# A change to a kernel

A Trainium2 kernel in raw Bass. Each change is traced through the code before it is run; then its result is given, and at the end why.

## The inputs

From the reference program:

~~~python
D_MODEL = 1024
BATCH = 1
SEQ = 1024
DEPTH = 1
GRID_W = 64
CTX_LEN = 256
HEAD_DIM = 64
DIFF_HEADS = 4
DIFF_V_DIM = 2 * HEAD_DIM
GQA_HEADS = 8
GQA_KV_HEADS = 2
MIX_WIDTH = DIFF_HEADS * DIFF_V_DIM + GQA_HEADS * HEAD_DIM
IN_SIZES = (DIFF_HEADS * 2 * HEAD_DIM, DIFF_HEADS * 2 * HEAD_DIM, DIFF_HEADS * DIFF_V_DIM,
            GQA_HEADS * HEAD_DIM, GQA_KV_HEADS * HEAD_DIM, GQA_KV_HEADS * HEAD_DIM)
IN_WIDTH = sum(IN_SIZES)
ROPE_THETA = 10000.0
Q_BLOCK = 128
N_EXPERTS = 64
N_GROUPS = 8
TOPK_GROUPS = 4
TOP_K = 8
EXPERT_DIM = 256
SHARED_DIM = 256
ROUTED_SCALE = 2.5
EXPERT_BLOCK = 256
N_MOD = 6
EPS = 1e-6
kernel_name = "hybrid_diffattn_gqa_moe_dit_block"
_drawn_inputs = setup_inputs
def setup_inputs(seed: int = 0) -> dict:
    key = jax.random.key(seed)
    ks = jax.random.split(key, 32)
    f32 = jnp.float32
    def nrm(k, shape, scale):
        return jax.random.normal(k, shape, f32) * scale
    def gain(k, shape):
        return 1.0 + 0.1 * jax.random.normal(k, shape, f32)
    L, D = DEPTH, D_MODEL
    return {
        "x": nrm(ks[0], (BATCH, SEQ, D), 1.0),
        "c": nrm(ks[1], (BATCH, D), 1.0),
        "ctx": nrm(ks[2], (BATCH, CTX_LEN, D), 1.0),
        "c_ctx": nrm(ks[3], (D,), 1.0),
        "w_mod": nrm(ks[4], (L, D, N_MOD * D), D ** -0.5),
        "b_mod": nrm(ks[5], (L, N_MOD * D), 0.02),
        "g_pre_mix": gain(ks[6], (L, D)),
        "g_post_mix": gain(ks[7], (L, D)),
        "w_in": nrm(ks[8], (L, D, IN_WIDTH), D ** -0.5),
        "q_norm_g": gain(ks[9], (L, HEAD_DIM)),
        "k_norm_g": gain(ks[10], (L, HEAD_DIM)),
        "lambda_q1": nrm(ks[11], (L, HEAD_DIM), 0.1),
        "lambda_k1": nrm(ks[12], (L, HEAD_DIM), 0.1),
        "lambda_q2": nrm(ks[13], (L, HEAD_DIM), 0.1),
        "lambda_k2": nrm(ks[14], (L, HEAD_DIM), 0.1),
        "subln_g": gain(ks[15], (L, DIFF_V_DIM)),
        "w_out": nrm(ks[16], (L, MIX_WIDTH, D), MIX_WIDTH ** -0.5),
        "g_pre_ffn": gain(ks[17], (L, D)),
        "g_post_ffn": gain(ks[18], (L, D)),
        "w_router": nrm(ks[19], (L, D, N_EXPERTS), D ** -0.5),
        "router_bias": nrm(ks[20], (L, N_EXPERTS), 0.01),
        "w_exp_gate": nrm(ks[21], (L, N_EXPERTS, D, EXPERT_DIM), D ** -0.5),
        "w_exp_up": nrm(ks[22], (L, N_EXPERTS, D, EXPERT_DIM), D ** -0.5),
        "w_exp_down": nrm(ks[23], (L, N_EXPERTS, EXPERT_DIM, D), EXPERT_DIM ** -0.5),
        "w_sh_gate": nrm(ks[24], (L, D, SHARED_DIM), D ** -0.5),
        "w_sh_up": nrm(ks[25], (L, D, SHARED_DIM), D ** -0.5),
        "w_sh_down": nrm(ks[26], (L, SHARED_DIM, D), SHARED_DIM ** -0.5),
    }
def setup_inputs(seed=0):
    import zlib
    import numpy as np
    out = dict(_drawn_inputs(seed))
    spreads = {}
    factors = {}
    for name, (base, spread) in spreads.items():
        noise = np.random.default_rng([zlib.crc32(name.encode()), seed]).standard_normal(out[name].shape)
        drawn = base * np.exp(spread * noise) if base else spread * noise
        out[name] = __import__('jax').numpy.asarray(drawn.astype(out[name].dtype))
    for name, factor in factors.items():
        out[name] = (out[name] * factor).astype(out[name].dtype)
    return out
~~~

## The kernel

This version passes the check below. Parts that the changes do not touch are left out, as marked.

~~~python
import math
from contextlib import ExitStack
import numpy as np
import concourse.bass as bass
from concourse import mybir
F32 = mybir.dt.float32
F32R = mybir.dt.float32r
BF16 = mybir.dt.bfloat16
I32 = mybir.dt.int32
U32 = mybir.dt.uint32
ALU = mybir.AluOpType
ACT = mybir.ActivationFunctionType
AX = mybir.AxisListType
P = 128
D = 1024
KD = D // P
SEQ, CTX = 1024, 256
NT, NC = SEQ // P, CTX // P
KT_N = NT + NC
KEYS = SEQ + CTX
HD = 64
DH, GH, GKV = 4, 8, 2
NP = 8
NH = 2 * NP
QKW = 1664
# ... lines 26 to 28 left out
E, FE = 64, 256
NG, TOPG, TOPK = 8, 4, 8
GRID_W = 64
ROUTED_SCALE = 2.5
LAM_INIT = 0.8 - 0.6 * math.exp(-0.3 * 0)
EPS = 1e-6
BIG = 1e30
DIFF_V = 2 * HD
# ... lines 37 to 39 left out
SCALE = HD ** -0.5
class Build:
    def __init__(self, nc):
        self.nc = nc
    def sb(self, st, name, shape, dt=F32):
        return st.enter_context(self.nc.sbuf_tensor(name, shape, dt))
    def pb(self, st, name, shape, dt=F32):
        return st.enter_context(self.nc.psum_tensor(name, shape, dt))
    def sem(self, st, name):
        return st.enter_context(self.nc.semaphore(name))
def chain(eng, s, start=0):
    n = [0]
    def step(ins):
        n[0] += 1
        ins.then_inc(s, 1)
        eng.wait_ge(s, start + n[0])
    step.n = n
    return step
A1, B1, A1C, B1C = range(4)
A2, B2, G1, G2 = range(4)
# ... lines 60 to 66 stand in the diff
    with ExitStack() as ph:
        ring = b.sb(ph, "w_mod_ring", [P, SL, KD, SW])
        cs = b.sb(ph, "c_cols", [P, 2, KD])
        sg = b.sb(ph, "c_sig", [P, 2, KD])
        silu = b.sb(ph, "c_silu", [P, KD, 2])
        mrow = b.sb(ph, "mod_row", [2, 6, D])
        brow = b.sb(ph, "b_mod_row", [2, 6 * D])
        grow = b.sb(ph, "gain_row", [2, 4, D])
        lamv = b.sb(ph, "lambda_vecs", [P, 4, HD])
# ... lines 76 to 78 left out
        s_c = b.sem(ph, "c_loaded")
        s_small = b.sem(ph, "small_loaded")
        s_slab = [b.sem(ph, f"slab_loaded{u}") for u in range(SL)]
        s_exp = b.sem(ph, "m_exp")
# ... lines 83 to 89 left out
        s_dve = b.sem(ph, "m_dve")
# ... lines 91 to 95 left out
        def _(pool):
# ... lines 97 to 99 left out
        def _(sp):
# ... lines 101 to 138 left out
        def _(dve):
# ... lines 140 to 153 left out
            def bias(first, last):
                with dve.Fori(first, last) as i:
                    for u in range(SL):
                        dve.wait_ge(s_prod, i * SL + u + 1)
                        at = i * (SL * SW) + u * SW
# ... lines 159 to 161 left out
            nc.vector.scalar_tensor_tensor(mrow[:, 1], mrow[:, 1], 1.0, grow[:, 0], ALU.add, ALU.mult).then_inc(s_rows, 1)
# ... lines 163 to 165 left out
            nc.vector.tensor_tensor(mrow[:, 5], mrow[:, 5], grow[:, 3], ALU.mult).then_inc(s_rows, 1)
        @block.tensor
        def _(pe):
            pe.wait_ge(s_silu, 1)
            with pe.Fori(0, NS // SL) as i:
                for u in range(SL):
                    pe.wait_ge(s_slab[u], i * 16 + 16)
                    if u == 0:
                        with pe.If(i > 0):
                            pe.wait_ge(s_row, i * SL)
                            pe.nop()
# ... lines 177 to 183 stand in the diff
        kT = b.sb(ph, "kT", [P, 5, KEYS])
        xt = [b.sb(ph, f"x_tile{u}", [P, D]) for u in range(2)]
        hT = [b.sb(ph, f"hT{u}", [P, KD, P]) for u in range(2)]
        qk = b.sb(ph, "qk_rows", [P, QKW])
        t1 = b.sb(ph, "rope_a", [P, QKW])
        t2 = b.sb(ph, "rope_b", [P, QKW])
        rt = [b.sb(ph, f"rope_table{u}", [P, 2, HD]) for u in range(2)]
        junk = b.sb(ph, "square_out", [P, D], BF16)
# ... lines 192 to 196 left out
        psT = b.pb(ph, "ps_transpose", [P, 3, 512])
# ... lines 198 to 214 left out
        s_dve = b.sem(ph, "p_dve")
# ... lines 216 to 229 left out
        def _(sp):
            for u in range(2):
                sp.dma_start(xt[u][:], xa[u * P:(u + 1) * P, :]).then_inc(s_x[u], 16)
# ... lines 233 to 239 stand in the diff
                    sp.dma_start(qT_d[ds(i * 2 + u, 1), :, :, h].rearrange("o p j n -> (o p) j n"),
                                 qTs[h * HD:(h + 1) * HD]).then_inc(s_qd, 16)
            def turn(i, first=False):
                for u in range(2):
                    sp.wait_ge(s_T, i * NGR + (HG[u] + 2))
                    sp.dma_start(xt[u][:], xa[ds(i * (2 * P) + (2 + u) * P, P), :]).then_inc(s_x[u], 16)
                    if not first:
                        store(i - 1, u)
                for u in range(2):
                    sp.wait_ge(s_rope, i * 2 + (u + 1))
                    sp.dma_start(rt[u][:], rope[ds(i * (2 * P) + (2 + u) * P, P)]).then_inc(s_rt[u], 16)
# ... lines 251 to 254 left out
            for t in (TURNS - 2, TURNS - 1):
                for u in range(2):
                    store(t, u)
                cols = slice(0, done) if t == TURNS - 2 else slice(done, KEYS)
# ... lines 259 to 262 left out
        def _(act):
# ... lines 264 to 349 left out
        def _(dve):
            HEAD, STEPS = 3, 2 * (1 + 6 + 1)
# ... lines 352 to 357 left out
            def rotary(step, u, i):
# ... lines 359 to 367 left out
                for at, nh, gain, hs in normed:
                    X = qk[:, at:at + nh * HD].rearrange("p (h d) -> p h d", d=HD)
                    J = t2[:, at:at + nh * HD].rearrange("p (h d) -> p h d", d=HD)
# ... lines 371 to 412 left out
        def _(pe):
# ... lines 414 to 451 left out
            pe.wait_ge(s_win, KD * 16)
            turn(0, True)
            with pe.Fori(1, TURNS) as i:
                turn(i)
            t_qk(TURNS - 1, 0)
            t_qk(TURNS - 1, 1)
# ... lines 458 to 713 stand in the diff
        w_o = b.sb(ph, "w_out_sb", [P, KD, D])
        w_r = b.sb(ph, "w_router_sb", [P, KD, E])
        w_g = b.sb(ph, "w_shared_gu", [P, KD, 2 * FE])
        w_d = b.sb(ph, "w_shared_down", [P, 2, D])
        bias = b.sb(ph, "router_bias_row", [P, E])
        ot = [b.sb(ph, f"o_in{u}", [P, D]) for u in range(2)]
        xr = [b.sb(ph, f"x_in{u}", [P, D]) for u in range(2)]
        oT = [b.sb(ph, f"oT{u}", [P, KD, P]) for u in range(2)]
# ... lines 722 to 730 left out
        ms = b.sb(ph, "mean_squares", [P, 2, 8])
# ... lines 732 to 735 left out
        psT = b.pb(ph, "ps_t", [P, 2, 512])
# ... lines 737 to 739 left out
        S = {n: b.sem(ph, "r_" + n) for n in (
            "weights", "T", "Te", "proj", "sqP", "rs1", "x1", "sqX", "rs2", "h2", "logit", "expR", "gu", "expG",
            "act", "down", "yout", "routed", "h2_stored", "y_stored", "dve", "pool", "hold", "carry", "const")}
        s_o = [b.sem(ph, f"o_loaded{u}") for u in range(2)]
# ... lines 744 to 748 left out
        NW = 5
        @block.sync
        def _(sp):
# ... lines 752 to 757 stand in the diff
            with sp.Fori(0, TURNS - 1) as i:
                for u in range(2):
                    sp.wait_ge(S["T"], i * GR + (GO[u] + 2))
                    sp.dma_start(ot[u][:], o_d[ds(i * (2 * P) + (2 + u) * P, P), :]).then_inc(s_o[u], 16)
                    sp.wait_ge(S["x1"], i * 2 + (u + 1))
                    sp.dma_start(xr[u][:], a["tokens"][ds(i * (2 * P) + (CTX + (2 + u) * P), P), :]).then_inc(s_xr[u], 16)
            sp.wait_ge(S["const"], 48)
        @block.gpsimd
        def _(pool):
            with pool.Fori(0, TURNS) as i:
                for u in range(2):
                    m = ms[:, u]
                    pool.wait_ge(S["sqP"], i * 4 + (2 * u + 2))
                    nc.gpsimd.tensor_tensor(m[:, 2:3], m[:, 0:1], m[:, 1:2], ALU.add).then_inc(S["pool"], 1)
# ... lines 772 to 790 left out
        def _(act):
            for h in range(2):
                cols = slice(h * 512, (h + 1) * 512)
# ... lines 794 to 816 left out
                def exps(u):
                    act.wait_ge(S["logit"], i * 2 + (u + 1))
                    act.activation(sc[:, u], psR[:, 0:E], ACT.Exp, scale=-1.0).then_inc(S["expR"], 1)
                    act.wait_ge(S["gu"], i * 2 + (u + 1))
                    act.activation(ga[u][:], psG[:, 0:FE], ACT.Exp, scale=-1.0).then_inc(S["expG"], 1)
# ... lines 822 to 843 left out
        def _(dve):
# ... lines 845 to 849 left out
            with dve.Fori(0, TURNS) as i:
# ... lines 851 to 857 left out
                    nc.vector.tensor_tensor(X, tmp[:], xr[u][:], ALU.add).then_inc(S["x1"], 1)
# ... lines 859 to 871 left out
                def route(u):
# ... lines 873 to 903 left out
                    EN = entry[:, ds(i * 2 + u, 1)].rearrange("p o e c -> p (o e) c")
# ... lines 905 to 982 left out
        s_dve = b.sem(ph, "t_dve")
# ... lines 984 to 1081 left out
        S = {n: b.sem(ph, "e_" + n) for n in (
            "oh", "pieces", "piecesout", "tok", "xT", "hT", "gu", "exp", "act", "aTp",
            "aH", "aL", "dh", "dl", "dn", "y0", "y1", "target", "scat", "scatok", "landed", "dve", "carry", "zeroed")}
# ... lines 1085 to 1308 left out
def final(b, a, rows, mhalf, x1, y_d, out):
    nc = b.nc
    with ExitStack() as ph:
        yt = b.sb(ph, "y_tiles", [P, NT, D])
        junk = b.sb(ph, "f_square", [P, 2, D], BF16)
        ms = b.sb(ph, "f_mean", [P, 3, NT])
# ... lines 1315 to 1318 left out
        s_o = b.sem(ph, "f_out")
        s_dve = b.sem(ph, "f_dve")
# ... lines 1321 to 1323 left out
        def _(sp):
# ... lines 1325 to 1331 left out
        def _(act):
# ... lines 1333 to 1338 left out
        def _(pool):
# ... lines 1340 to 1345 left out
        def _(dve):
            step = chain(dve, s_dve)
            for t in range(NT):
                dve.wait_ge(s_rs, t + 1)
                step(nc.vector.scalar_tensor_tensor(yt[:, t], yt[:, t], ms[:, 2, t:t + 1], rows[:, G2], ALU.mult, ALU.mult))
                nc.vector.tensor_tensor(yt[:, t], yt[:, t], x1[:, t], ALU.add).then_inc(s_o, 1)
def ds(start, size):
    return bass.ds(start, size)
def program(nc, a, out):
    b = Build(nc)
    qT_d = nc.dram_tensor("qT_scratch", [KT_N, HD, NP, 2, P], F32).ap()
    kT_d = nc.dram_tensor("kT_scratch", [5, P, KEYS], F32).ap()
    mod_d = nc.dram_tensor("mod_scratch", [2, 6, D], F32).ap()
    o_d = nc.dram_tensor("o_scratch", [SEQ, D], F32).ap()
    h2_d = nc.dram_tensor("h2_scratch", [SEQ, D], F32).ap()
# ... lines 1361 to 1367 stand in the diff
        s_rows2 = b.sem(top, "later_rows_loaded")
        with ExitStack() as kv:
# ... lines 1370 to 1386 stand in the diff
        experts(b, a, ident, part, count, entry, rank, tab, h2_d, y_d)
        final(b, a, rows, mhalf, x1, y_d, out)
def rope_table():
    n = HD // 4
    inv = np.float32(10000.0) ** (-np.arange(n, dtype=np.float32) / np.float32(n))
    row = np.repeat(np.arange(SEQ // GRID_W), GRID_W).astype(np.float32)[:, None] * inv
    col = np.tile(np.arange(GRID_W), SEQ // GRID_W).astype(np.float32)[:, None] * inv
    t = np.zeros((KEYS, 2, HD), np.float32)
# ... lines 1395 to 1419 left out
~~~

## The check

Each version is built for the chip and then run in the instruction-level simulator with its race detector on. The run must end, and the outputs must be finite and agree with the reference within bounds. A version can fail by a data race, a semaphore race, a deadlock, NaN or inf, wrong values, a read of memory that it has not written, or a refusal by the build. The simulator fills memory that was never written with NaN and refuses most reads of bytes that still belong to an earlier tile.

## Change 1, to the kernel above

~~~diff
--- before.py
+++ after.py
@@ -60,7 +60,7 @@
 def spread(eng, mod_d, dst, table, s_):
     for r, (who, src) in enumerate(table):
         eng.dma_start(dst[:, r], mod_d[who:who + 1, src, :].broadcast_to([P, D])).then_inc(s_, 16)
-def modulation(b, a, ident, rows1, rows, nlam, mhalf, w_in, s_win, mod_d):
+def modulation(b, a, ident, rows1, nlam, mhalf, w_in, s_win, mod_d):
     nc = b.nc
     SL, SW = 4, 256
     NS = 6 * D // SW
@@ -177,7 +177,7 @@
                     for k in range(KD):
                         last = nc.tensor.matmul(ps[0:2, u, 0:SW], silu[:, k], ring[:, u, k], start=(k == 0), stop=(k == KD - 1))
                     last.then_inc(s_prod, 1)
-def projections(b, a, ident, rows, later_rows, s_rows2, mod_d, mhalf, w_in, s_win, vv, qT_d, kT_d):
+def projections(b, a, ident, rows, mhalf, w_in, s_win, vv, qT_d, kT_d):
     nc = b.nc
     TURNS = KT_N // 2
     with ExitStack() as ph:
@@ -233,7 +233,6 @@
                 sp.dma_start(rt[u][:], rope[u * P:(u + 1) * P]).then_inc(s_rt[u], 16)
             sp.dma_start(gq[:], a["q_norm_g"].broadcast_to([P, HD])).then_inc(s_gain, 16)
             sp.dma_start(gk[:], a["k_norm_g"].broadcast_to([P, HD])).then_inc(s_gain, 16)
-            spread(sp, mod_d, later_rows, [(0, 4), (0, 3), (0, 2), (0, 5)], s_rows2)
             def store(i, u):
                 sp.wait_ge(s_Te, first_qk(i, u) + 4)
                 for h in range(2):
@@ -458,256 +457,432 @@
 def attention(b, a, ident, nlam, mhalf, vv, qT_d, kT_d, o_d):
     nc = b.nc
     NKH = 10
-    KORDER = [8, 9, 0, 1, 2, 3, 4, 5, 6, 7]
-    NAD = 4
-    CW = [(0, 512), (512, 512), (1024, 256)]
-    def pair(k):
-        return (k // 2 + DH) % NP
+    QB = 4
+    KEEP = 4
+    units = []
+    for qb in range(SEQ // (QB * P)):
+        units += [("d", qb, p) for p in range(DH)]
+        units += [("g", qb * QB + t, h) for t in range(QB) for h in range(GKV)]
+    NU = len(units)
+    def n_steps(u):
+        return 4 if units[u][0] == "d" else 2
+    first = [sum(n_steps(v) for v in range(u)) for u in range(NU + 1)]
+    NS = first[NU]
+    n_low = [sum(KT_N for v in range(u) if units[v][0] == "g") for u in range(NU + 1)]
+    n_diff = [sum(1 for v in range(u) if units[v][0] == "d") for u in range(NU + 1)]
+    n_mix = [sum(4 for v in range(u) if units[v][0] == "d") for u in range(NU + 1)]
+    MID = {"d": {1: 1, 3: 2, 6: 3}, "g": {4: 1}}
+    def kv_head(u, row):
+        kind, _, p = units[u]
+        return 2 * p + row if kind == "d" else 2 * DH + p
+    def q_cols(u, i, row):
+        at = row * 512 + i * P if units[u][0] == "d" else (2 * i + row) * P
+        return slice(at, at + P)
+    def q_width(u):
+        return 1024 if units[u][0] == "d" else 512
+    def slots(u, i):
+        return (i, None) if units[u][0] == "d" else (2 * i, 2 * i + 1)
     with ExitStack() as ph:
-        qd = b.sb(ph, "q_twice", [P, 2, NP * P])
-        q2 = b.sb(ph, "q_high_low", [P, 2, NP * P], F32R)
-        ks = b.sb(ph, "k_twice", [P, 3, KEYS])
-        kh = b.sb(ph, "k_high", [P, NKH, KEYS], F32R)
-        kl = b.sb(ph, "k_low", [P, NKH, KEYS], F32R)
-        pr = b.sb(ph, "probs", [P, 2, KEYS])
-        pT = b.sb(ph, "probsT", [P, 2, KT_N, P])
-        mx = b.sb(ph, "chunk_max", [P, 4, 4])
-        nb = b.sb(ph, "neg_max", [P, 4])
-        sm = b.sb(ph, "chunk_sum", [P, 4, 4])
-        rs = b.sb(ph, "row_scale", [P, 8])
-        o1 = b.sb(ph, "o_first", [P, DIFF_V])
-        o2 = b.sb(ph, "o_diff", [P, DIFF_V])
-        oj = b.sb(ph, "o_square", [P, DIFF_V])
-        ob = b.sb(ph, "o_tile", [P, D])
+        qd = b.sb(ph, "q_twice", [P, 1024])
+        qh = b.sb(ph, "q_high", [P, 2, 1024], F32R)
+        ql = b.sb(ph, "q_low", [P, 2, 1024], F32R)
+        ks = b.sb(ph, "k_twice", [P, 2, KEYS])
+        k2 = b.sb(ph, "k_high_low", [P, NKH, KEYS], F32R)
+        vg = b.sb(ph, "v_high_low", [P, KT_N, GKV, 2, HD], F32R)
+        pr = b.sb(ph, "probs", [P, 2, 4, KEYS])
+        pb = b.sb(ph, "probs_second", [P, 2, KEYS])
+        pd = b.sb(ph, "probsT", [P, KEEP, 512])
+        pg = b.sb(ph, "probsT_high_low", [P, KEEP, 2, 512], F32R)
+        oT = b.sb(ph, "oT_head", [P, 512])
+        ow = b.sb(ph, "o_head", [P, 4, P])
+        oq = b.sb(ph, "o_square", [P, 4, P])
+        ob = b.sb(ph, "o_tile", [P, 2, 512])
         sg = b.sb(ph, "sub_gain", [P, DIFF_V])
-        psS = b.pb(ph, "ps_scores", [P, 3, 512])
-        psP = b.pb(ph, "ps_probsT", [P, 3, 512])
-        psO = b.pb(ph, "ps_out", [P, 2, 512])
-        s_q = [b.sem(ph, f"qT_loaded{h}") for h in range(2)]
-        s_qh = [b.sem(ph, f"q_high_ready{h}") for h in range(2)]
-        s_ql = [b.sem(ph, f"q_low_ready{h}") for h in range(2)]
-        s_ka = [b.sem(ph, f"k_loaded{h}") for h in range(NAD)]
-        s_ks = [b.sem(ph, f"k_last_loaded{h}") for h in range(NKH - NAD)]
+        id2 = b.sb(ph, "ident_twice", [P, HD])
+        nm = b.sb(ph, "neg_max", [P, 2, 4])
+        sm = b.sb(ph, "row_sum", [P, 3, 4, 2])
+        cs = b.sb(ph, "second_scale", [P, 2, 2])
+        rs = b.sb(ph, "row_scale", [P, 4])
+        ms = b.sb(ph, "o_mean", [P, 3, 4])
+        psS = b.pb(ph, "ps_scores", [P, 5, 512])
+        psT = b.pb(ph, "ps_probsT", [P, 2, 512])
+        psO = b.pb(ph, "ps_out", [P, 512])
+        s_q = b.sem(ph, "q_loaded")
+        s_qh = b.sem(ph, "q_high_ready")
+        s_ql = b.sem(ph, "q_low_ready")
+        s_k = [b.sem(ph, f"k_loaded{j}") for j in range(2)]
         s_kh = b.sem(ph, "k_high_ready")
         s_kl = b.sem(ph, "k_low_ready")
-        s_kph = b.sem(ph, "k_high_by_pool")
-        s_kpl = b.sem(ph, "k_low_by_pool")
+        s_vh = b.sem(ph, "v_high_ready")
+        s_vl = b.sem(ph, "v_low_ready")
         s_g = b.sem(ph, "sub_gain_loaded")
-        s_qk = b.sem(ph, "scores_chunk")
-        s_nb = b.sem(ph, "neg_max_ready")
-        s_exp = b.sem(ph, "probs_chunk")
-        s_tp = b.sem(ph, "probsT_chunk")
-        s_pta = b.sem(ph, "probsT_by_act")
-        s_ptd = b.sem(ph, "probsT_by_dve")
+        s_id = b.sem(ph, "ident_twice_ready")
+        s_sa = b.sem(ph, "scores_first")
+        s_sb = b.sem(ph, "scores_second")
+        s_ma = b.sem(ph, "max_first")
+        s_m2 = b.sem(ph, "middle_bank_read")
+        s_mb = b.sem(ph, "max_second")
+        s_ea = b.sem(ph, "probs_first")
+        s_eb = b.sem(ph, "probs_second")
+        s_c = b.sem(ph, "second_scale_ready")
+        s_cs = b.sem(ph, "second_scaled")
+        s_mix = b.sem(ph, "probs_mixed")
+        s_tr = b.sem(ph, "probsT_done")
+        s_ev = b.sem(ph, "probsT_out")
+        s_lo = b.sem(ph, "probsT_low_out")
         s_pv = b.sem(ph, "pv_done")
+        s_oT = b.sem(ph, "oT_out")
+        s_ob = b.sem(ph, "o_back")
         s_of = b.sem(ph, "o_bank_read")
         s_ov = b.sem(ph, "o_mean_square")
         s_or = b.sem(ph, "o_rstd")
-        s_ob = b.sem(ph, "o_part")
-        s_od = b.sem(ph, "o_stored")
-        s_obfree = b.sem(ph, "o_tile_free")
-        s_carry = b.sem(ph, "a_carry")
+        s_o = b.sem(ph, "o_ready")
+        s_od = [b.sem(ph, f"o_stored{j}") for j in range(2)]
         s_dve = b.sem(ph, "a_dve")
         block = ph.enter_context(nc.Block())
-        C3 = 3 * NH
-        HALF = NP // 2
-        def k_slot(n):
-            return ks[:, (n - 4) % 3] if n >= 4 else (pr if n < 2 else pT[:].rearrange("p a t n -> p a (t n)"))[:, n % 2]
-        def q_high(act, t, h):
-            act.wait_ge(s_q[h], t * 32 + 32)
-            act.activation(q2[:, h], qd[:, h], ACT.Copy).then_inc(s_qh[h], 1)
-        def q_low(dve, t, h):
-            dve.wait_ge(s_qh[h], t + 1)
-            nc.vector.tensor_tensor(q2[HD:P, h], qd[HD:P, h], q2[HD:P, h].bitcast(F32), ALU.subtract).then_inc(s_ql[h], 1)
+        S = psS[:].rearrange("p b n -> p (b n)")
         @block.sync
         def _(sp):
-            sp.dma_start(sg[:], a["subln_g"].broadcast_to([P, DIFF_V])).then_inc(s_g, 16)
-            def load_q(tile, h):
+            def load_k(hd):
+                if hd >= 2:
+                    sp.wait_ge(s_kl, hd - 1)
                 for r in range(2):
-                    sp.dma_start(qd[r * HD:(r + 1) * HD, h].rearrange("p (j a n) -> p j a n", j=HALF, a=2),
-                                 qT_d[ds(tile, 1), :, (1 - h) * HALF:(2 - h) * HALF].rearrange("o p j a n -> (o p) j a n")).then_inc(s_q[h], 16)
-            def load_k(n):
-                p, h = divmod(KORDER[n], 2)
+                    sp.dma_start(ks[r * HD:(r + 1) * HD, hd % 2],
+                                 kT_d[hd // 2, (hd % 2) * HD:(hd % 2 + 1) * HD, :]).then_inc(s_k[hd % 2], 16)
+            def load_q(u):
+                kind, t, p = units[u]
+                if u >= 1:
+                    sp.wait_ge(s_ql, u)
                 for r in range(2):
                     rr = slice(r * HD, (r + 1) * HD)
-                    s_ = s_ka[n] if n < NAD else s_ks[n - NAD]
-                    sp.dma_start(k_slot(n)[rr], kT_d[p, h * HD:(h + 1) * HD, :]).then_inc(s_, 16)
+                    if kind == "d":
+                        for c in range(2):
+                            sp.dma_start(qd[rr, c * 512:(c + 1) * 512].rearrange("p (t n) -> p t n", n=P),
+                                         qT_d[NC + t * QB:NC + (t + 1) * QB, :, p, c].rearrange("t p n -> p t n")).then_inc(s_q, 16)
+                    else:
+                        sp.dma_start(qd[rr, 0:512].rearrange("p (j n) -> p j n", n=P),
+                                     qT_d[NC + t, :, DH:NP, p]).then_inc(s_q, 16)
+            def store(u):
+                kind, t, p = units[u]
+                sp.wait_ge(s_o, u + 1)
+                if kind == "d":
+                    sp.dma_start(o_d[t * QB * P:(t + 1) * QB * P, p * DIFF_V:(p + 1) * DIFF_V].rearrange("(t p) n -> p t n", p=P),
+                                 ob[:, u % 2].rearrange("p (t n) -> p t n", n=P)).then_inc(s_od[u % 2], 16)
+                else:
+                    sp.dma_start(o_d[t * P:(t + 1) * P, 512 + p * 256:512 + (p + 1) * 256], ob[:, u % 2, 0:256]).then_inc(s_od[u % 2], 16)
+            sp.dma_start(sg[:], a["subln_g"].broadcast_to([P, DIFF_V])).then_inc(s_g, 16)
             load_k(0)
-            load_q(NC, 0)
-            for n in range(1, NAD + 3):
-                load_k(n)
-            load_q(NC, 1)
-            for n in range(NAD + 3, NKH):
-                sp.wait_ge(s_kpl, n - NAD - 2)
-                load_k(n)
-            with sp.Fori(0, NT - 1) as i:
-                for h in range(2):
-                    sp.wait_ge(s_ql[h], i + 1)
-                    sp.sem_inc(s_carry, 1)
-                    load_q(i + (NC + 1), h)
-            sp.wait_ge(s_ql[0], NT)
-            load_q(NC, 0)
+            load_q(0)
+            load_k(1)
+            load_q(1)
+            for hd in range(2, NKH):
+                load_k(hd)
+                if hd == 7:
+                    load_q(2)
+            for u in range(NU):
+                if 0 < u < NU - 2:
+                    load_q(u + 2)
+                if u >= 1:
+                    store(u - 1)
+            store(NU - 1)
+            sp.wait_ge(s_od[0], ((NU + 1) // 2) * 16)
+            sp.wait_ge(s_od[1], (NU // 2) * 16)
+        n_qdma = [sum(4 if units[v][0] == "d" else 2 for v in range(u)) for u in range(NU + 1)]
+        def rstd(pool, u):
+            pool.wait_ge(s_ov, n_diff[u] + 1)
+            nc.gpsimd.tensor_tensor(ms[:, 2], ms[:, 1], mhalf[:, 0:4], ALU.pow).then_inc(s_or, 1)
         @block.gpsimd
         def _(pool):
-            pool.sem_inc(s_obfree, 1)
-            for n in range(NAD, NKH):
-                hd = KORDER[n]
-                pool.wait_ge(s_ks[n - NAD], 32)
-                nc.gpsimd.tensor_copy(kh[:, hd], k_slot(n)).then_inc(s_kph, 1)
-                pool.wait_ge(s_kph, n - NAD + 1)
-                nc.gpsimd.tensor_tensor(kl[:, hd], k_slot(n), kh[:, hd].bitcast(F32), ALU.subtract).then_inc(s_kpl, 1)
-            with pool.Fori(0, NT) as i:
-                for p in range(DH):
-                    pool.wait_ge(s_ov, i * DH + (p + 1))
-                    nc.gpsimd.tensor_tensor(rs[:, 5:6], rs[:, 3:4], mhalf[:, 0:1], ALU.pow).then_inc(s_or, 1)
-                pool.wait_ge(s_ob, i * DH + DH)
-                pool.wait_ge(s_of, i * NH + (NH + 2))
-                pool.sem_inc(s_carry, 1)
-                pool.dma_start(o_d[ds(i * P, P), :], ob[:]).then_inc(s_od, 16)
-                pool.wait_ge(s_od, i * 16 + 16)
-                pool.sem_inc(s_obfree, 1)
+            def mix(u, i):
+                s, n = first[u] + i, n_mix[u] + i
+                B = pb[:, s % 2]
+                A = pr[:, u % 2, i]
+                pool.wait_ge(s_c, n + 1)
+                nc.gpsimd.tensor_scalar(B, B, cs[:, n % 2, 1:2], None, ALU.mult).then_inc(s_cs, 1)
+                pool.wait_ge(s_cs, n + 1)
+                nc.gpsimd.tensor_tensor(A, A, B, ALU.add).then_inc(s_mix, 1)
+            def rstd(u):
+                pool.wait_ge(s_ov, n_diff[u] + 1)
+                nc.gpsimd.tensor_tensor(ms[:, 2], ms[:, 1], mhalf[:, 0:4], ALU.pow).then_inc(s_or, 1)
+            for i in range(4):
+                mix(0, i)
+            for u in range(1, NU + 1):
+                if u >= 2 and units[u - 2][0] == "d":
+                    rstd(u - 2)
+                if u < NU and units[u][0] == "d":
+                    for i in range(4):
+                        mix(u, i)
+            if units[NU - 1][0] == "d":
+                rstd(NU - 1)
         @block.scalar
         def _(act):
-            act.sem_inc(s_exp, 3)
-            for n in range(NAD):
-                act.wait_ge(s_ka[n], 32)
-                act.activation(kh[:, KORDER[n]], k_slot(n), ACT.Copy).then_inc(s_kh, 1)
-                if n == 0:
-                    q_high(act, 0, 0)
-            def exps(i, k):
-                act.wait_ge(s_nb, i * NH + (k + 1))
-                for j, (o, w) in enumerate(CW):
-                    act.activation(pr[:, k % 2, o:o + w], psS[:, j, 0:w], ACT.Exp, bias=nb[:, k % 4:k % 4 + 1],
-                                   scale=SCALE, accum_out=sm[:, k % 4, j:j + 1]).then_inc(s_exp, 1)
-            exps(0, 0)
-            with act.Fori(0, NT) as i:
-                for k in range(NH):
-                    for j in (0, 2):
-                        o, w = CW[j]
-                        act.wait_ge(s_tp, i * C3 + (3 * k + j + 1))
-                        act.activation(pT[:, k % 2, o // P:(o + w) // P], psP[:, j, 0:w].rearrange("p (t n) -> p t n", n=P),
-                                       ACT.Copy).then_inc(s_pta, 1)
-                    exps(i, k + 1)
-                    if k == 2:
-                        q_high(act, i, 1)
-                    if k == 10:
-                        act.wait_ge(s_qk, i * C3 + C3 // 2)
-                        q_high(act, i + 1, 0)
+            def k_high(hd):
+                act.wait_ge(s_k[hd % 2], (hd // 2 + 1) * 32)
+                act.activation(k2[:, hd], ks[:, hd % 2], ACT.Copy).then_inc(s_kh, 1)
+            def q_high(u):
+                act.wait_ge(s_q, n_qdma[u + 1] * 16)
+                if u >= 2:
+                    act.wait_ge(s_sb, first[u - 1])
+                w = q_width(u)
+                act.activation(qh[:, u % 2, 0:w], qd[:, 0:w], ACT.Copy, scale=SCALE).then_inc(s_qh, 1)
+            def exp_a(u, i):
+                s, (x, _) = first[u] + i, slots(u, i)
+                act.wait_ge(s_ma, s + 1)
+                act.wait_ge(s_m2, s + 1)
+                if u >= 2:
+                    act.wait_ge(s_tr, (u - 1) * KT_N)
+                act.activation(pr[:, u % 2, x], S[:, 0:KEYS], ACT.Exp, bias=nm[:, s % 2, 0:1],
+                               accum_out=sm[:, u % 3, x, 0:1]).then_inc(s_ea, 1)
+            def exp_b(u, i):
+                s, (x, y) = first[u] + i, slots(u, i)
+                act.wait_ge(s_mb, s + 1)
+                if y is None:
+                    if n_mix[u] + i >= 2:
+                        act.wait_ge(s_mix, n_mix[u] + i - 1)
+                    dst, acc = pb[:, s % 2], sm[:, u % 3, x, 1:2]
+                else:
+                    dst, acc = pr[:, u % 2, y], sm[:, u % 3, y, 0:1]
+                act.activation(dst, S[:, KEYS:2 * KEYS], ACT.Exp, bias=nm[:, s % 2, 1:2], accum_out=acc).then_inc(s_eb, 1)
+            def out_p(u, kt):
+                g = u * KT_N + kt
+                act.wait_ge(s_tr, g + 1)
+                if g >= KEEP:
+                    act.wait_ge(s_pv, g - KEEP + 1)
+                dst = pd[:, g % KEEP] if units[u][0] == "d" else pg[:, g % KEEP, 0]
+                act.activation(dst, psT[:, g % 2], ACT.Copy).then_inc(s_ev, 1)
+            def out_o(u):
+                act.wait_ge(s_pv, (u + 1) * KT_N)
+                if u >= 1:
+                    act.wait_ge(s_ob, u)
+                act.activation(oT[:], psO[:], ACT.Copy).then_inc(s_oT, 1)
+            for hd in range(2):
+                k_high(hd)
+                if hd == 0:
+                    q_high(0)
+            late = list(range(2, NKH))
+            for i in range(n_steps(0)):
+                exp_a(0, i)
+                k_high(late.pop(0))
+                exp_b(0, i)
+                if i == 0:
+                    q_high(1)
+            act.activation(vg[:, :, :, 0], vv[:, :, 512:640].rearrange("p t (h d) -> p t h d", d=HD), ACT.Copy).then_inc(s_vh, 1)
+            for u in range(NU):
+                nxt = n_steps(u + 1) if u + 1 < NU else 0
+                mid = MID[units[u + 1][0]] if u + 1 < NU else {}
+                pend = []
+                if u + 1 < NU:
+                    pend = [(u + 1, 0)]
+                for kt in range(KT_N):
+                    out_p(u, kt)
+                    if kt == 0 and pend:
+                        exp_a(*pend[0])
+                    if kt == 1 and pend:
+                        exp_b(*pend[0])
+                        pend = []
+                    if kt == 4 and u + 2 < NU:
+                        q_high(u + 2)
+                    if kt >= 1 and kt - 1 in mid:
+                        exp_a(u + 1, mid[kt - 1])
+                    if kt >= 2 and kt - 2 in mid:
+                        exp_b(u + 1, mid[kt - 2])
+                    if late and kt in (2, 5):
+                        k_high(late.pop(0))
+                out_o(u)
         @block.vector
         def _(dve):
-            dve.sem_inc(s_of, 2)
+            step = chain(dve, s_dve)
             dve.wait_ge(s_g, 16)
-            first = chain(dve, s_dve)
-            first(nc.vector.tensor_scalar_mul(sg[:], sg[:], 1.0 - LAM_INIT))
-            for n in range(NAD):
-                hd = KORDER[n]
-                dve.wait_ge(s_kh, n + 1)
-                nc.vector.tensor_tensor(kl[:, hd], k_slot(n), kh[:, hd].bitcast(F32), ALU.subtract).then_inc(s_kl, 1)
-                if n == 0:
-                    q_low(dve, 0, 0)
-            STEPS = NH * 3 + DH * (2 + 3) + GH * 2
-            def maxes(step, i, k):
-                for j, (o, w) in enumerate(CW):
-                    dve.wait_ge(s_qk, i * C3 + (3 * k + j + 1))
-                    ins = nc.vector.reduce_max(mx[:, k % 4, j:j + 1], psS[:, j, 0:w], AX.X)
-                    if j == 1:
-                        step(ins)
-                step(ins)
-                step(nc.vector.reduce_max(mx[:, k % 4, 3:4], mx[:, k % 4, 0:3], AX.X))
-                nc.vector.tensor_scalar_mul(nb[:, k % 4:k % 4 + 1], mx[:, k % 4, 3:4], -SCALE).then_inc(s_nb, 1)
-            maxes(first, 0, 0)
-            with dve.Fori(0, NT) as i:
-                step = chain(dve, s_dve, i * STEPS + 4)
-                def finish(k):
-                    p, h = pair(k), k % 2
-                    dve.wait_ge(s_pv, i * NH + (k + 1))
-                    r = rs[:, 0:1]
-                    step(nc.vector.reduce_sum(r, sm[:, k % 4, 0:3], AX.X))
-                    step(nc.vector.reciprocal(rs[:, 1:2], r))
-                    r = rs[:, 1:2]
-                    if p < DH and h == 0:
-                        nc.vector.tensor_scalar_mul(o1[:], psO[:, k % 2, 0:DIFF_V], r).then_inc(s_of, 1)
-                    elif p < DH:
-                        step(nc.vector.tensor_tensor(rs[:, 2:3], r, nlam[:], ALU.mult))
-                        dve.wait_ge(s_of, i * NH + (k + 2))
-                        nc.vector.scalar_tensor_tensor(o2[:], psO[:, k % 2, 0:DIFF_V], rs[:, 2:3], o1[:], ALU.mult, ALU.add).then_inc(s_of, 1)
-                        dve.wait_ge(s_of, i * NH + (k + 3))
-                        nc.vector.tensor_tensor_reduce(out=oj[:], in0=o2[:], in1=o2[:], scale=1.0 / DIFF_V, scalar=EPS,
-                                                       op0=ALU.mult, op1=ALU.add, accum_out=rs[:, 3:4]).then_inc(s_ov, 1)
-                        dve.wait_ge(s_or, i * DH + (p + 1))
-                        nc.vector.scalar_tensor_tensor(ob[:, p * DIFF_V:(p + 1) * DIFF_V], o2[:], rs[:, 5:6], sg[:],
-                                                       ALU.mult, ALU.mult).then_inc(s_ob, 1)
-                    else:
-                        j = p - DH
-                        at = 512 + (j + 4 * h) * HD
-                        nc.vector.tensor_scalar_mul(ob[:, at:at + HD], psO[:, k % 2, 0:HD], r).then_inc(s_of, 1)
-                for k in range(NH):
-                    maxes(step, i, k + 1)
-                    o, w = CW[1]
-                    dve.wait_ge(s_tp, i * C3 + (3 * k + 2))
-                    nc.vector.tensor_copy(pT[:, k % 2, o // P:(o + w) // P], psP[:, 1, 0:w].rearrange("p (t n) -> p t n", n=P)).then_inc(s_ptd, 1)
-                    if k == 2:
-                        dve.wait_ge(s_obfree, i + 1)
-                    if k >= 2:
-                        finish(k - 2)
-                    if k == 3:
-                        q_low(dve, i, 1)
-                    if k == 11:
-                        q_low(dve, i + 1, 0)
-                finish(NH - 2)
-                finish(NH - 1)
-                assert step.n[0] == STEPS, step.n[0]
+            step(nc.vector.tensor_scalar_mul(sg[:], sg[:], 1.0 - LAM_INIT))
+            nc.vector.tensor_tensor(id2[:], ident[:, 0:HD], ident[:, HD:P], ALU.add).then_inc(s_id, 1)
+            def k_low(hd):
+                dve.wait_ge(s_kh, hd + 1)
+                nc.vector.tensor_tensor(k2[HD:P, hd], ks[HD:P, hd % 2], k2[HD:P, hd].bitcast(F32), ALU.subtract).then_inc(s_kl, 1)
+            def q_low(u):
+                dve.wait_ge(s_qh, u + 1)
+                w = q_width(u)
+                nc.vector.scalar_tensor_tensor(ql[:, u % 2, 0:w], qd[:, 0:w], SCALE, qh[:, u % 2, 0:w].bitcast(F32),
+                                               ALU.mult, ALU.subtract).then_inc(s_ql, 1)
+            def max_a(s):
+                dve.wait_ge(s_sa, s + 1)
+                if s >= 2:
+                    dve.wait_ge(s_ea, s - 1)
+                nc.vector.tensor_reduce(nm[:, s % 2, 0:1], S[:, 0:KEYS], AX.X, ALU.max, negate=True).then_inc(s_ma, 1)
+                nc.vector.tensor_reduce(nm[:, s % 2, 2:3], S[:, KEYS:1536], AX.X, ALU.max, negate=True).then_inc(s_m2, 1)
+            def max_b(s):
+                dve.wait_ge(s_sb, s + 1)
+                if s >= 2:
+                    dve.wait_ge(s_eb, s - 1)
+                step(nc.vector.tensor_reduce(nm[:, s % 2, 3:4], S[:, 1536:2 * KEYS], AX.X, ALU.max, negate=True))
+                dve.wait_ge(s_m2, s + 1)
+                nc.vector.tensor_tensor(nm[:, s % 2, 1:2], nm[:, s % 2, 2:3], nm[:, s % 2, 3:4], ALU.min).then_inc(s_mb, 1)
+            def second_scale(u, i):
+                if units[u][0] != "d":
+                    return
+                s, n = first[u] + i, n_mix[u] + i
+                dve.wait_ge(s_ea, s + 1)
+                dve.wait_ge(s_eb, s + 1)
+                step(nc.vector.reciprocal(cs[:, n % 2, 0:1], sm[:, u % 3, i, 1:2]))
+                if n >= 2:
+                    dve.wait_ge(s_cs, n - 1)
+                nc.vector.scalar_tensor_tensor(cs[:, n % 2, 1:2], sm[:, u % 3, i, 0:1], nlam[:, 0:1], cs[:, n % 2, 0:1],
+                                               ALU.mult, ALU.mult).then_inc(s_c, 1)
+            def low_p(u, kt):
+                if units[u][0] != "g":
+                    return
+                g = u * KT_N + kt
+                dve.wait_ge(s_ev, g + 1)
+                nc.vector.tensor_tensor(pg[:, g % KEEP, 1], psT[:, g % 2], pg[:, g % KEEP, 0].bitcast(F32), ALU.subtract).then_inc(s_lo, 1)
+            def finish(u):
+                dve.wait_ge(s_ob, u + 1)
+                if u >= 2:
+                    dve.wait_ge(s_od[u % 2], (u // 2) * 16)
+                step(nc.vector.reciprocal(rs[:], sm[:, u % 3, :, 0]))
+                if units[u][0] == "d":
+                    nc.vector.tensor_tensor(ow[:], psO[:].rearrange("p (t n) -> p t n", n=P),
+                                            rs[:].unsqueeze(2).broadcast_to([P, 4, P]), ALU.mult).then_inc(s_of, 1)
+                    dve.wait_ge(s_of, u + 1)
+                    step(nc.vector.tensor_tensor(oq[:], ow[:], ow[:], ALU.mult))
+                    step(nc.vector.tensor_reduce(ms[:, 0], oq[:], AX.X, ALU.add))
+                    nc.vector.tensor_scalar(ms[:, 1], ms[:, 0], 1.0 / DIFF_V, EPS, ALU.mult, ALU.add).then_inc(s_ov, 1)
+                else:
+                    nc.vector.tensor_tensor(ob[:, u % 2, 0:256].rearrange("p (j d) -> p j d", d=HD),
+                                            psO[:, 0:256].rearrange("p (j d) -> p j d", d=HD),
+                                            rs[:].unsqueeze(2).broadcast_to([P, 4, HD]), ALU.mult).then_inc(s_of, 1)
+                    dve.wait_ge(s_of, u + 1)
+                    dve.sem_inc(s_o, 1)
+            def finish_norm(u):
+                if units[u][0] != "d":
+                    return
+                dve.wait_ge(s_or, n_diff[u] + 1)
+                step(nc.vector.tensor_tensor(ow[:], ow[:], ms[:, 2].unsqueeze(2).broadcast_to([P, 4, P]), ALU.mult))
+                nc.vector.tensor_tensor(ob[:, u % 2].rearrange("p (t n) -> p t n", n=P), ow[:],
+                                        sg[:].unsqueeze(1).broadcast_to([P, 4, P]), ALU.mult).then_inc(s_o, 1)
+            late = list(range(2, NKH))
+            k_low(0)
+            q_low(0)
+            k_low(1)
+            for i in range(n_steps(0)):
+                max_a(i)
+                max_b(i)
+                k_low(late.pop(0))
+                second_scale(0, i)
+                if i == 0:
+                    q_low(1)
+            dve.wait_ge(s_vh, 1)
+            nc.vector.tensor_tensor(vg[:, :, :, 1], vv[:, :, 512:640].rearrange("p t (h d) -> p t h d", d=HD),
+                                    vg[:, :, :, 0].bitcast(F32), ALU.subtract).then_inc(s_vl, 1)
+            for u in range(NU):
+                mid = MID[units[u + 1][0]] if u + 1 < NU else {}
+                if u + 1 < NU:
+                    max_a(first[u + 1])
+                for kt in range(KT_N):
+                    if kt == 0 and u + 1 < NU:
+                        max_b(first[u + 1])
+                    low_p(u, kt)
+                    if kt == 1 and u >= 1:
+                        finish(u - 1)
+                    if kt == 2:
+                        if u + 1 < NU:
+                            second_scale(u + 1, 0)
+                        if late:
+                            k_low(late.pop(0))
+                    if kt == 5 and late:
+                        k_low(late.pop(0))
+                    if kt == 4 and u >= 1:
+                        finish_norm(u - 1)
+                    if kt == 5 and u + 2 < NU:
+                        q_low(u + 2)
+                    if kt in mid:
+                        max_a(first[u + 1] + mid[kt])
+                    if kt >= 1 and kt - 1 in mid:
+                        max_b(first[u + 1] + mid[kt - 1])
+                    if kt >= 3 and kt - 3 in mid:
+                        second_scale(u + 1, mid[kt - 3])
+            finish(NU - 1)
+            finish_norm(NU - 1)
         @block.tensor
         def _(pe):
-            def qk_(i, k):
-                p, h = pair(k), k % 2
-                hd = min(p, 4) * 2 + h
-                if k % 8 == 0:
-                    pe.wait_ge(s_ql[(k // 8) % 2], i + (k // NH + 1))
-                n = KORDER.index(hd)
-                if n < NAD:
-                    pe.wait_ge(s_kl, n + 1)
+            def qk(u, i):
+                s = first[u] + i
+                if i == 0:
+                    pe.wait_ge(s_ql, u + 1)
+                pe.wait_ge(s_kl, kv_head(u, 1) + 1)
+                if s >= 1:
+                    pe.wait_ge(s_ea, s)
+                for row, at, key, w in ((0, 0, 0, 512), (0, 512, 512, 512), (0, 1024, 1024, 256), (1, 1280, 0, 256),
+                                        (1, 1536, 256, 512), (1, 2048, 768, 512)):
+                    if at == 1024 and s >= 1:
+                        pe.wait_ge(s_eb, s)
+                    cols = q_cols(u, i, row)
+                    for part in (qh, ql):
+                        last = nc.tensor.matmul(S[:, at:at + w], part[:, u % 2, cols], k2[:, kv_head(u, row), key:key + w],
+                                                start=(part is qh), stop=(part is ql))
+                    if at == 1280:
+                        last.then_inc(s_sa, 1)
+                last.then_inc(s_sb, 1)
+            def tr(u, kt):
+                g = u * KT_N + kt
+                if g >= 2:
+                    v = (g - 2) // KT_N
+                    if units[v][0] == "g":
+                        pe.wait_ge(s_lo, n_low[v] + (g - 2) % KT_N + 1)
+                    else:
+                        pe.wait_ge(s_ev, g - 1)
+                for j in range(4):
+                    if kt == 0:
+                        if units[u][0] == "d":
+                            pe.wait_ge(s_mix, n_mix[u] + j + 1)
+                        else:
+                            pe.wait_ge(s_ea, first[u] + j // 2 + 1)
+                            pe.wait_ge(s_eb, first[u] + j // 2 + 1)
+                    last = nc.tensor.transpose(psT[:, g % 2, j * P:(j + 1) * P], pr[:, u % 2, j, kt * P:(kt + 1) * P], ident[:])
+                last.then_inc(s_tr, 1)
+            def pv(u, kt):
+                g = u * KT_N + kt
+                pe.wait_ge(s_ev, g + 1)
+                if kt == 0 and u >= 1:
+                    pe.wait_ge(s_of, u)
+                if units[u][0] == "d":
+                    p = units[u][2]
+                    last = nc.tensor.matmul(psO[:], vv[:, kt, p * DIFF_V:(p + 1) * DIFF_V], pd[:, g % KEEP],
+                                            start=(kt == 0), stop=(kt == KT_N - 1))
                 else:
-                    pe.wait_ge(s_kpl, n - NAD + 1)
-                at = (k % 8) * P
-                for j, (o, w) in enumerate(CW):
-                    pe.wait_ge(s_exp, i * C3 + (3 * k + j + 1))
-                    for part in (kh, kl):
-                        last = nc.tensor.matmul(psS[:, j, 0:w], q2[:, (k // 8) % 2, at:at + P], part[:, hd, o:o + w],
-                                                start=(part is kh), stop=(part is kl))
-                    last.then_inc(s_qk, 1)
-            def pv(i, k):
-                p, h = pair(k), k % 2
-                c, w = (p * DIFF_V, DIFF_V) if p < DH else (512 + h * HD, HD)
-                for t in range(KT_N):
-                    if t == 0:
-                        pe.wait_ge(s_of, i * NH + (k + 1))
-                        pe.wait_ge(s_pta, i * (2 * NH) + (2 * k + 1))
-                    if t == 4:
-                        pe.wait_ge(s_ptd, i * NH + (k + 1))
-                    if t == 8:
-                        pe.wait_ge(s_pta, i * (2 * NH) + (2 * k + 2))
-                    last = nc.tensor.matmul(psO[:, k % 2, 0:w], pT[:, k % 2, t], vv[:, t, c:c + w],
-                                            start=(t == 0), stop=(t == KT_N - 1))
+                    pe.wait_ge(s_vl, 1)
+                    pe.wait_ge(s_lo, n_low[u] + kt + 1)
+                    for part in range(2):
+                        last = nc.tensor.matmul(psO[:], vg[:, kt, units[u][2]].rearrange("p a d -> p (a d)"), pg[:, g % KEEP, part],
+                                                start=(kt + part == 0), stop=(kt == KT_N - 1 and part == 1))
                 last.then_inc(s_pv, 1)
-            qk_(0, 0)
-            with pe.Fori(0, NT) as i:
-                for k in range(NH):
-                    qk_(i, k + 1)
-                    for j, (o, w) in enumerate(CW):
-                        pe.wait_ge(s_exp, i * C3 + (3 * k + j + 4))
-                        if k >= 1:
-                            if j == 1:
-                                pe.wait_ge(s_ptd, i * NH + k)
-                            else:
-                                pe.wait_ge(s_pta, i * (2 * NH) + (2 * k - 1 + j // 2))
-                        for t in range(w // P):
-                            last = nc.tensor.transpose(psP[:, j, t * P:(t + 1) * P], pr[:, k % 2, o + t * P:o + (t + 1) * P], ident[:])
-                        last.then_inc(s_tp, 1)
-                    if k >= 1:
-                        pv(i, k - 1)
-                pv(i, NH - 1)
-def output_and_router(b, a, ident, rows, s_rows2, mhalf, x1, entry, mask, before, part, count, o_d, h2_d, y_d):
+            def back(u):
+                pe.wait_ge(s_oT, u + 1)
+                for j in range(4):
+                    if units[u][0] == "d":
+                        last = nc.tensor.transpose(psO[:, j * P:(j + 1) * P], oT[:, j * P:(j + 1) * P], ident[:])
+                    else:
+                        pe.wait_ge(s_id, 1)
+                        last = nc.tensor.matmul(psO[:, j * HD:(j + 1) * HD], oT[:, j * P:(j + 1) * P], id2[:], start=True, stop=True)
+                last.then_inc(s_ob, 1)
+            for i in range(n_steps(0)):
+                qk(0, i)
+            qk(1, 0)
+            LAG = 3
+            for u in range(NU):
+                mid = MID[units[u + 1][0]] if u + 1 < NU else {}
+                for kt in range(KT_N):
+                    tr(u, kt)
+                    if kt == 1 and u >= 1:
+                        back(u - 1)
+                    if kt >= LAG:
+                        pv(u, kt - LAG)
+                    if kt in mid:
+                        qk(u + 1, mid[kt])
+                if u + 2 < NU:
+                    qk(u + 2, 0)
+                for kt in range(KT_N - LAG, KT_N):
+                    pv(u, kt)
+            back(NU - 1)
+def output_and_router(b, a, ident, rows, s_rows2, mod_d, mhalf, x1, entry, mask, before, part, count, o_d, h2_d, y_d):
     nc = b.nc
     TURNS = NT // 2
     with ExitStack() as ph:
@@ -752,6 +927,7 @@
             for u in range(2):
                 sp.dma_start(ot[u][:], o_d[u * P:(u + 1) * P, :]).then_inc(s_o[u], 16)
                 sp.dma_start(xr[u][:], a["tokens"][CTX + u * P:CTX + (u + 1) * P, :]).then_inc(s_xr[u], 16)
+            spread(sp, mod_d, rows, [(0, 4), (0, 3), (0, 2), (0, 5)], s_rows2)
             sp.dma_start(before[:], a["k_before"]).then_inc(S["const"], 16)
             sp.dma_start(part[:, 0:1], a["k_part"]).then_inc(S["const"], 16)
             sp.dma_start(count[:], a["k_count"]).then_inc(S["const"], 16)
@@ -1361,7 +1537,6 @@
     y_d = nc.dram_tensor("y_scratch", [SEQ + P, D], F32).ap()
     with ExitStack() as top:
         ident = b.sb(top, "ident", [P, P])
-        rows = b.sb(top, "mod_rows", [P, 4, D])
         nlam = b.sb(top, "neg_lambda", [P, 1])
         mhalf = b.sb(top, "minus_half_eps", [P, 32])
         s_win = b.sem(top, "w_in_loaded")
@@ -1370,17 +1545,18 @@
             with ExitStack() as ph:
                 w_in = ph.enter_context(nc.sbuf_tensor("w_in_sb", [P, KD, INW], F32, side="right"))
                 rows1 = ph.enter_context(nc.sbuf_tensor("first_norm_rows", [P, 4, D], F32, side="right"))
-                modulation(b, a, ident, rows1, rows, nlam, mhalf, w_in, s_win, mod_d)
+                modulation(b, a, ident, rows1, nlam, mhalf, w_in, s_win, mod_d)
                 vv = b.sb(kv, "values", [P, KT_N, VW])
-                projections(b, a, ident, rows1, rows, s_rows2, mod_d, mhalf, w_in, s_win, vv, qT_d, kT_d)
+                projections(b, a, ident, rows1, mhalf, w_in, s_win, vv, qT_d, kT_d)
             attention(b, a, ident, nlam, mhalf, vv, qT_d, kT_d, o_d)
+        rows = b.sb(top, "mod_rows", [P, 4, D])
         x1 = b.sb(top, "x1", [P, NT, D])
         entry = b.sb(top, "entries", [P, NT, E, NPC], BF16)
         mask = b.sb(top, "chosen", [P, NT, E], BF16)
         before = b.sb(top, "before", [P, P])
         part = b.sb(top, "partition", [P, 2])
         count = b.sb(top, "count_row", [P, 9 * P])
-        output_and_router(b, a, ident, rows, s_rows2, mhalf, x1, entry, mask, before, part, count, o_d, h2_d, y_d)
+        output_and_router(b, a, ident, rows, s_rows2, mod_d, mhalf, x1, entry, mask, before, part, count, o_d, h2_d, y_d)
         rank = b.sb(top, "rank", [P, NT, E])
         tab = b.sb(top, "block_table", [1, 6, P + 8], I32)
         routing_tables(b, ident, before, part, entry, mask, rank, tab)
~~~

### Trace

1. Hunks in order.
- `modulation` drops its `rows` parameter.
- `projections` drops `later_rows`, `s_rows2` and `mod_d`.
- The `spread(...)` of four rows leaves its SP block.
- `attention` is rewritten as unrolled units. It has new SBUF tiles, PSUM `psS` (5 banks), `psT` (2) and `psO` (1), and about 34 semaphores.
- `output_and_router` gains `mod_d` and issues `spread` on SP.
- `program` allocates `rows` after the `kv` stack closes.

2. Space in `attention`, bytes per partition.
- qd 4096, qh and ql 16384, ks 10240, k2 51200, vg 10240, pr 40960, pb 10240, pd 8192, pg 16384.
- oT, ow and oq 6144, ob 4096, sg and id2 768, small tiles 208. Sum 179152.
- The top stack holds 644. `vv` at 10 × 640 × 4 (VW is unprinted; 512 + 128 columns are read) is 25600. Total 205396.
- The Trainium skill puts usable SBUF near 208 KiB, 212992 bytes, so it fits by about 7.4 KiB.
- PSUM is 5 + 2 + 1 = 8 banks.

3. Unit tables. There are 2 blocks of 4 "d" and 8 "g" units, so NU = 24. Steps are 4 and 2, so NS = 64. Every `first[u]` is even, so `s` and the mix index `n` share parity. That matters because `pb[:, s % 2]` is guarded through `n`: `exp_b` waits `s_mix >= n - 1`, so mix n-2, the last user of that half, is done.

4. Layout against the old code. Old g columns were `512 + (j + 4 * h) * HD`; the store uses `512 + p * 256` with j·64 inside, the same. The g load `qT_d[NC + t, :, DH:NP, p]` gives j = 0..3 of kv head p, and `kv_head` gives 8 + p. A d unit loads c = 0, 1 at c·512, matching `row * 512 + i * P`. SCALE is applied once in `qh`, once in `ql`, and no longer in Exp. k2 holds high in partitions 0–63 and low in 64–127 against q repeated twice, so the qh and ql passes give the full product.

5. Scores in PSUM. Row 0 spans columns 0–1279, row 1 spans 1280–2559, and bank 2 holds pieces of both. Does the second start spoil the first? The group at 1024 has stopped before the group at 1280 starts. The skill says `first_mm` clears bits, not data, so finished columns survive. No matmul crosses a bank: 1280+256 = 1536, 1536+512 = 2048, 2048+512 = 2560.

6. Bank conflicts on `psS`. `max_a` waits `s_sa`, raised after the 1280 piece, while PE continues in banks 3 and 4. `exp_a` touches banks 0–2 only after `s_ma` and `s_m2`. `exp_b` follows `s_mb`. `qk(s)` writes banks 0–1 after `s_ea >= s`, and from bank 2 on after `s_eb >= s`. DVE's bank 3–4 read precedes `s_mb`, which precedes `s_eb`.

7. `nm` reuse. Does `max_a(s)` overwrite `nm[..., 2:3]` before max_b(s-2) read it? `s_sa >= s+1` implies `s_eb >= s`, hence that `s_mb` increment. The read-after-write inside `max_b` has `dve.wait_ge(s_m2, s + 1)` and a `step`.

8. Prologue.
- PE qk(0,0) needs `s_kl >= 2` and `s_ql >= 1`; DVE does k_low(0), q_low(0), k_low(1) first.
- ACT: exp_a(0,0), k_high(2), exp_b(0,0), q_high(1). DVE: max_a, max_b, k_low(2), second_scale(0,0), q_low(1).
- SP issues load_q(1) after `s_ql >= 1` and load_k(2) after `s_kl >= 1`.
- qk(1,0) needs `s_kl >= 4`, met inside the four prologue trips, which reach k_low(5).
- load_k(7) needs 6, met. load_q(2) follows, before ACT's q_high(2) at kt 4.

9. Trip u = 0. k_high(6), k_high(7) come at kt 2 and 5 on ACT, with k_low at the same kt on DVE. At kt 2 ACT first needs max_a of step 5, which DVE did at kt 1. At kt 5, exp_b(1,2) needs max_b from DVE kt 4 and mix(1,0), from second_scale at kt 2. qk(2,0) needs `s_kl >= 6`, present. No cycle.

10. Middle trip, u = 1. Pool order is mix(1), rstd(0), mix(2). rstd(0) waits finish(0), at DVE kt 1, which waits `back(0)` at PE kt 1, which waits out_o(0). second_scale(2,0) comes later, at kt 2. exp_b(2,1) at kt 3 waits only for mix(1,3), ahead of rstd(0) on Pool. finish_norm(0) at kt 4 then gets `s_or`. SP issues load_q(3) before store(0), so q_high(3) is not held.

11. Probability ring. tr(g) reuses `psT[g % 2]` after `s_ev >= g - 1`, or after `s_lo` for g units, so the later DVE read is covered. At u = 4, kt 0, `v` is 3, a d unit, and the `s_ev` branch applies. `out_p` waits pv(g-4), issued after the preceding transpose at the latest. `low_p` follows `s_ev`, so its pg half is free too. `pr[u % 2]` is rewritten after `s_tr >= (u-1)*10`, every transpose of u-2.

12. `psO`. ACT reads after `s_pv`; PE `back` after `s_oT`; DVE after `s_ob`; pv(u,0) after `s_of >= u`. oT is rewritten after `s_ob >= u`. For g, rows 64–127 carry the v-low product and `id2` adds both halves; all 128 rows are written.

13. `sm[u % 3]`. exp_a(u+2,0) follows out_o(u), which follows pv(u,0) and therefore finish(u-1), the last reader. Mixing gives A + B·nlam·sA/sB, divided by sA: the intended difference. Rewrites of `cs[:, n % 2, 1:2]`, which Pool reads, wait `s_cs >= n - 1`.

14. Queries and DMA semaphores. load_q(u) waits `s_ql >= u`, so `s_q` never mixes two units; counts are 4 and 2 DMAs. `qh[u % 2]` waits `s_sb >= first[u-1]`. Stores alternate `s_od`, with `(u // 2) * 16` waits; each parity ends at 12·16 = 192, awaited by SP.

15. `s_o` is raised by both an engine instruction and `dve.sem_inc`. The latter follows `s_of >= u + 1`, raised by a DVE instruction behind the previous norm in a strict FIFO, so increments keep unit order.

16. Operands. Each DVE instruction has at most one PSUM input; Pool uses only SBUF; the two-input DVE operations start in matching partitions (0 or 64). F32R matmul operands are written as F32R by ACT or DVE.

17. Last trip u = 23 (g). `mid` is empty, no q or qk remains, the last pv is issued, then `back(23)` and `finish(23)`. Pool's final rstd is skipped since unit 22 and 23 are g.

18. `rows`. `spread` fills four rows from `mod_d` on SP and raises `s_rows2` to 64, still passed to the consumer. The waiting lines are left out. `rows` is taken before `x1`, live through `final`; the earlier code held the same 16 KiB there, so later totals do not grow.

19. Weighing: every traced buffer closes on a wait and no cycle appears. The riskiest new access is the shared bank 2 of `psS`, closed by `act.wait_ge(s_m2, s + 1)` and PE's `s_eb` wait at 1024. A pass is forecast, with leftover doubt in unprinted lines and the long unrolled schedule.

Verdict before the run: it passes the check (chance of passing: 85 in 100).

### Result

The version passed the check. It also gave the right result on a Trainium2 chip.

## Why change 1 passed

A near version deadlocked:

~~~text
DeadlockException: Deadlock detected!
simulate(): machine quiescent with 54 timeline(s) still parked — deadlock:
  core 0 I-1522: parked on SemWait { wait: SyncWait { sync_type: semaphore, id: 142, ant_name: Some("k_low_ready"), wait_mode: sem_ge_imm, wait_value: Some(8), wait_reg: None }, receive_overhead_ns: 0 }
  core 0 I-1679: parked on SemWait { wait: SyncWait { sync_type: semaphore, id: 164, ant_name: Some("o_mean_square"), wait_mode: sem_ge_imm, wait_value: Some(1), wait_reg: None }, receive_overhead_ns: 35 }
[cut]
~~~

From that version to this one:

~~~diff
--- before.py
+++ after.py
@@ -578,6 +578,8 @@
             for hd in range(2, NKH):
                 load_k(hd)
+                if hd == 7:
+                    load_q(2)
             for u in range(NU):
-                if u + 2 < NU:
+                if 0 < u < NU - 2:
                     load_q(u + 2)
                 if u >= 1:
@@ -592,20 +594,25 @@
         @block.gpsimd
         def _(pool):
-            for u in range(NU):
-                if units[u][0] != "d":
-                    continue
-                for i in range(4):
-                    s, n = first[u] + i, n_mix[u] + i
-                    B = pb[:, s % 2]
-                    A = pr[:, u % 2, i]
-                    pool.wait_ge(s_c, n + 1)
-                    nc.gpsimd.tensor_scalar(B, B, cs[:, n % 2, 1:2], None, ALU.mult).then_inc(s_cs, 1)
-                    pool.wait_ge(s_cs, n + 1)
-                    nc.gpsimd.tensor_tensor(A, A, B, ALU.add).then_inc(s_mix, 1)
-                    if i == 1 and u > 0 and units[u - 1][0] == "d":
-                        rstd(pool, u - 1)
-                nxt = u + 1
-                if nxt >= NU or units[nxt][0] != "d":
-                    rstd(pool, u)
+            def mix(u, i):
+                s, n = first[u] + i, n_mix[u] + i
+                B = pb[:, s % 2]
+                A = pr[:, u % 2, i]
+                pool.wait_ge(s_c, n + 1)
+                nc.gpsimd.tensor_scalar(B, B, cs[:, n % 2, 1:2], None, ALU.mult).then_inc(s_cs, 1)
+                pool.wait_ge(s_cs, n + 1)
+                nc.gpsimd.tensor_tensor(A, A, B, ALU.add).then_inc(s_mix, 1)
+            def rstd(u):
+                pool.wait_ge(s_ov, n_diff[u] + 1)
+                nc.gpsimd.tensor_tensor(ms[:, 2], ms[:, 1], mhalf[:, 0:4], ALU.pow).then_inc(s_or, 1)
+            for i in range(4):
+                mix(0, i)
+            for u in range(1, NU + 1):
+                if u >= 2 and units[u - 2][0] == "d":
+                    rstd(u - 2)
+                if u < NU and units[u][0] == "d":
+                    for i in range(4):
+                        mix(u, i)
+            if units[NU - 1][0] == "d":
+                rstd(NU - 1)
         @block.scalar
         def _(act):
~~~

The easiest place to break was in-order queues that wait in circles around unit 0 and unit 1.

Queries: at `u = 0`, `kt == 4`, ACT runs `q_high(2)`, while `k_high(7)` comes behind it at `kt == 5`. `load_k(9)` waits `s_kl >= 8`, which needs `k_low(7)` and so `k_high(7)`. The near version issued `load_q(2)` behind `load_k(9)`, closing a cycle; the message's `k_low_ready` wait for 8 is that wait. Here `if hd == 7: load_q(2)` follows `load_k(7)`, whose wait for 6 is met by `k_low(5)` in the prologue.

Norm: the near Pool block ran `rstd` of unit 0 after `mix` step 1 of unit 1. Steps 2 and 3 stood behind it, but `tr(1, 0)` waits for all four, and `back(0)`, which `finish(0)` needs, comes after `tr(1, 1)`. The `o_mean_square` wait for 1 is likely this one. Here all four mixes of unit 1 precede `rstd(0)`.

The message names semaphores, not engines. The two cycles are separate in the code; neither fix alone was run. The deciding rule comes from the code: each wait holds everything behind it on its queue.

The trace in hindsight. The forecast was right. Steps 8 to 10 decided it: `load_q(2)` follows `load_k(7)`, whose wait for 6 the prologue meets, and Pool runs mix(1), rstd(0), mix(2). None of the three named the cycle that `load_k(9)` would close on `k_high(7)`. Step 2 took `vv` as 640 columns because VW is unprinted, and step 18 rested on the left-out wait on `s_rows2`. The pass settles both for this build and run.

To carry over. When loads share one in-order issuing queue, or a helper shares one with the work that its own input depends on, follow each wait to its producer and check that nothing ahead of that producer needs an item queued behind the wait. Do this for the first units, where prologue leftovers mix with the steady loop.
